# A change to a kernel

A Trainium2 kernel in raw Bass. Each change is traced through the code before it is run; then its result is given, and at the end why.

## The inputs

From the reference program:

~~~python
D_MODEL = 1024
BATCH = 1
SEQ = 512
DEPTH = 2
HGRN_HEADS = 4
HGRN_KEY = 128
HGRN_VAL = 128
HGRN_KW = HGRN_HEADS * HGRN_KEY
HGRN_VW = HGRN_HEADS * HGRN_VAL
HGRN_CHUNK = 64
POOL_WINDOWS = (2, 4, 8, 16)
POOL_GROUP = 128
POOL_WIDTH = POOL_GROUP * len(POOL_WINDOWS)
FOX_HEADS = 16
FOX_HEAD_DIM = 64
FOX_WIDTH = FOX_HEADS * FOX_HEAD_DIM
FOX_BLOCK = 128
EVEN_IN = 2 * HGRN_KW + 2 * HGRN_VW + 2 * POOL_WIDTH
EVEN_MIX = HGRN_VW + POOL_WIDTH
ODD_IN = 4 * FOX_WIDTH + FOX_HEADS
N_EVEN = (DEPTH + 1) // 2
N_ODD = DEPTH // 2
EPS = 1e-6
N_MIXERS = 3
CHUNK = 64
D_FF = 2816
LN_EPS = 1e-5
NORM_EPS = 1e-6
DN_ALPHA = (2 * DEPTH) ** 0.25
DN_BETA = (8 * DEPTH) ** -0.25
GLA_HEADS = 4
GLA_DK = D_MODEL // (2 * GLA_HEADS)
GLA_DV = D_MODEL // GLA_HEADS
GLA_KEY = GLA_HEADS * GLA_DK
GLA_VAL = GLA_HEADS * GLA_DV
GLA_RANK = 16
GLA_TAU = 16.0
GLA_SPLITS = (GLA_KEY, GLA_KEY, GLA_VAL, GLA_VAL, GLA_RANK)
RET_HEADS = 4
RET_DK = D_MODEL // RET_HEADS
ROPE_BASE = 10000.0
def setup_inputs(seed=0):
    out = dict(first_inputs(seed))
    for name, value in second_inputs(seed + 1).items():
        if name != "x":
            out[name + "_2"] = value
    return out
def setup_inputs(seed=0):
    import zlib
    import numpy as np
    out = dict(_drawn_inputs(seed))
    spreads = {}
    factors = {'hgrn_lb': 6.727,
     'hgrn_onorm_g': 6.816,
     'pool_scale': 7.462,
     'fox_qnorm_g': 8.0,
     'fox_knorm_g': 8.0,
     'gla_b_gate_2': 6.227,
     'gla_norm_g_2': 8.0,
     'ret_norm_g_2': 8.0}
    for name, (base, spread) in spreads.items():
        noise = np.random.default_rng([zlib.crc32(name.encode()), seed]).standard_normal(out[name].shape)
        drawn = base * np.exp(spread * noise) if base else spread * noise
        out[name] = __import__('jax').numpy.asarray(drawn.astype(out[name].dtype))
    for name, factor in factors.items():
        out[name] = (out[name] * factor).astype(out[name].dtype)
    return out
~~~

## The kernel

This version passes the check below. Parts that the changes do not touch are left out, as marked.

~~~python
from collections import defaultdict
from contextlib import ExitStack
import numpy as np
import concourse.bass as bass
from concourse import mybir
F32 = mybir.dt.float32
F32R = mybir.dt.float32r
BF16 = mybir.dt.bfloat16
I32 = mybir.dt.int32
ALU = mybir.AluOpType
ACT = mybir.ActivationFunctionType
AX = mybir.AxisListType.X
MULT, ADD, SUB, MAX, MIN = ALU.mult, ALU.add, ALU.subtract, ALU.max, ALU.min
P = 128
T = 512
NT = T // P
D = 1024
KD = D // P
# ... lines 19 to 22 left out
NH = 4
# ... lines 24 to 32 left out
    at, out = 0, {}
# ... lines 34 to 102 left out
AT = {p: n for n, p in enumerate(PIECES)}
def _slots():
    where, before, last = [], [], {}
# ... lines 106 to 121 left out
    def up(self):
        self.n += 1
        return self.k.sem(self.name), 1
    def at(self):
        return self.k.sem(self.name), self.n
# ... lines 127 to 131 left out
class K:
# ... lines 133 to 141 left out
    def up(self, name, key, step=1):
        self.count[signal(name)] += step
        self.table[name, key] = self.count[signal(name)]
        return self.sem(name), step
    def at(self, name, key):
        assert not self.known or (name, key) in self.known, (name, key)
        return self.sem(name), self.known.get((name, key), 1)
# ... lines 149 to 151 left out
        at, size = COLS[name]
# ... lines 153 to 157 left out
    def vc(self, name, j, n=1):
        return self.vcol[:, 0, self.vec[name] + j:self.vec[name] + j + n]
RING = 5
AR = 3
# ... lines 162 to 182 left out
        at = {"qf": 0, "vg": 1024, "ub": 2048}[what] + i * P
# ... lines 184 to 205 left out
    at = i * 256 + (P if what == "b" else 0)
    return columns(a["ffn_w_in_2"][l, w], at, at + DFF)
def sync_piece(k, n):
    if n >= SLOTS:
        k.nc.sync.wait_ge(*k.at("w_lo", n - SLOTS))
    for dst, src in halves(k, n):
        k.nc.sync.dma_start(dst, src).then_inc(*k.up(f"loaded{buffer(n)}", n, 16))
def gpsimd_gate(k, n):
    raw = k.w_raw[:, buffer(n), :].rearrange("p (c n) -> p c n", n=D)
    k.nc.gpsimd.wait_ge(*k.at(f"loaded{buffer(n)}", n))
    k.nc.gpsimd.wait_ge(*k.at("gate", PIECES[n][0]))
# ... lines 217 to 239 left out
    for kk in range(KD):
        project_step(k, n, kk, 0, b0)
        ins = project_step(k, n, kk, 1, b1)
    return ins
def project_one(k, n, c, b):
    for kk in range(KD):
        ins = project_step(k, n, kk, c, b)
# ... lines 247 to 251 left out
def project_half(k, S, n, half, banks):
    for kk in range(KD):
        if kk % 2 == 0:
            k.nc.tensor.wait_ge(*k.at("h_lo", (S, half, kk // 2)))
# ... lines 256 to 260 left out
    for kk in range(KD):
# ... lines 262 to 264 left out
        ins = k.nc.tensor.matmul(o, k.h_hi[:, kk, x], k.lo(n)[:, w], start=False, stop=kk == KD - 1)
    return ins
def flip(i, b):
    return b ^ 4 if i == 0 else b
# ... lines 269 to 273 left out
    t, half = OUTS[j]
# ... lines 275 to 278 left out
def tensor_out(k, n, ready, free, order=(0, 1), hi=None, lo=None):
# ... lines 280 to 287 left out
    for j in range(8):
        if j >= 4:
            pe.wait_ge(*k.at("acc", (n, j - 4)))
            out_part(k, n, j, order[0], True, False, hi, lo)
        ins = out_part(k, n, j, order[1], False, True, hi, lo)
        ins.then_inc(*(k.up("out", (n, j)) if j < 7 else k.up("used", n)))
def tensor_exit(k, B, n, ready, free, turn, free_turn, order=(0, 1), x=None, n0=None, ready0=(), x0=None):
# ... lines 295 to 313 left out
    for j in range(4, 8):
        pe.wait_ge(*k.at("acc", (n, j - 4)))
# ... lines 316 to 332 left out
def vector_out(k, n, j, alpha=False, bank=None):
    t, half = OUTS[j]
# ... lines 335 to 337 left out
        ins = k.nc.vector.scalar_tensor_tensor(dst, dst, ALPHA, b, MULT, ADD)
    else:
        ins = k.nc.vector.scalar_tensor_tensor(dst, b, 1.0, dst, MULT, ADD)
    ins.then_inc(*k.up("acc", (n, j)))
def evacuated(n):
    return [("acc", (n, 4 + j)) for j in range(4)]
# ... lines 344 to 350 left out
def tensor_turn_tile(k, B, t, turn):
    pe, half = k.nc.tensor, t // 2
    pe.wait_ge(*k.at(*turn(t)))
    for j in range(KD):
        if t == 2 and j % 2 == 0:
            pe.wait_ge(*k.at("h_lo", (B, 0, j // 2)))
        at = (j % 2) * 256 + (t % 2) * P
# ... lines 358 to 375 left out
def vector_features(k, B, half):
    ve, x = k.nc.vector, HALF[half]
# ... lines 378 to 384 left out
    for m in range(4):
        ve.wait_ge(*k.at("h_hi", (B, half, m)))
        ve.tensor_tensor(k.h_lo[:, 2 * m:2 * m + 2, x], k.bank[m][:].rearrange("p (c n) -> p c n", c=2),
                         k.h_hi[:, 2 * m:2 * m + 2, x].bitcast(F32), SUB).then_inc(*k.up("h_lo", (B, half, m)))
# ... lines 389 to 392 left out
def scalar_feature(k, B, half, m, gain, shift):
    sc, x = k.nc.scalar, HALF[half]
    if m % 2 == 0:
# ... lines 396 to 399 left out
        if m >= 2:
            sc.wait_ge(*k.at("h_lo", (B, half, m - 2)))
# ... lines 402 to 404 left out
    else:
        for j in (2 * m, 2 * m + 1):
            sc.wait_ge(*k.at("h_fv", (B, half, j)))
            sc.activation(k.h_hi[:, j, x], k.val[:, j % 4, x], ACT.Copy).then_inc(*k.up("h_hi", (B, half, j)))
def vector_feature(k, B, half, m, gain, shift):
    ve, x = k.nc.vector, HALF[half]
    if m % 2 == 1:
        ve.wait_ge(*k.at("turned", (B, half, 3)))
        for j in (2 * m, 2 * m + 1):
            if m >= 2:
                ve.wait_ge(*k.at("h_lo", (B, half, m - 2)))
# ... lines 416 to 418 left out
def vector_feature_rest(k, B, half, m):
    ve, x = k.nc.vector, HALF[half]
# ... lines 421 to 424 left out
        ins = ve.tensor_tensor(k.h_lo[:, j, x], k.val[:, j % 4, x], k.h_hi[:, j, x].bitcast(F32), SUB)
    ins.then_inc(*k.up("h_lo", (B, half, m)))
def scalar_modulated_tile(k, B, t, ready, rest):
# ... lines 428 to 432 left out
    sc.activation(rest, k.acc[:, t, :].rearrange("p (a b) -> p a b", a=2), ACT.Square, accum_out=x
# ... lines 434 to 442 left out
def vector_modulated(k, B):
    ve, col, l = k.nc.vector, k.col8[:, 0, :], MODULATED[B]
    ve.wait_ge(*k.at("mod", (l, "scale")))
    ve.tensor_scalar(col, k.mod[:, l, 8:16], 1.0, None, ADD).then_inc(*k.dve.up())
    ve.wait_ge(*k.dve.at())
    ve.tensor_tensor(col, col, k.vc("norm_g", l * 8, 8), MULT).then_inc(*k.up("col8", B))
def vector_stats(k, B, n, j):
    ve, s, t, half = k.nc.vector, k.stat[:, j // 2, :], j // 2, j % 2
    ve.wait_ge(*k.at("acc", (n, j)))
    ve.bn_stats(s[:, 6 * half:6 * half + 6], k.acc[:, t, half * T:(half + 1) * T]).then_inc(*k.dve.up())
def vector_norm_tile(k, B, t):
    ve, s, x = k.nc.vector, k.stat[:, t, :], k.acc[:, t, :]
# ... lines 455 to 461 left out
    ve.scalar_tensor_tensor(x, x, s[:, 14:15], k.lnb[:], MULT, ADD).then_inc(*k.up("norm", (B, t)))
# ... lines 463 to 473 left out
def vector_exit(k, B, n, alpha=False, between=None):
# ... lines 475 to 491 left out
    if between is not None:
# ... lines 493 to 495 left out
def gpsimd_norm(k, B, before):
    po = k.nc.gpsimd
    l, m = NORM[B]
    if before:
        po.wait_ge(*k.at(*before))
    po.dma_start(k.lng[:], k.a["ln_g_2"][l, m].partition_broadcast(P)).then_inc(*k.up("ln_rows", B, 16))
    po.dma_start(k.lnb[:], k.a["ln_b_2"][l, m].partition_broadcast(P)).then_inc(*k.up("ln_rows", B, 16))
MODULATED = {"even": 0, "odd": 1}
NORM = {"gla": (0, 0), "ffn01": (0, 1), "ffn10": (0, 2), "ret": (1, 0), "ffn11": (1, 1), "end": (1, 2)}
STREAM = {"even": lambda t: ("diag", ("even", t)), "odd": lambda t: ("diag", ("odd", t)),
          "ffn00": lambda t: ("acc", (AT["odd", "out", 3], 2 * t + 1)),
# ... lines 507 to 509 left out
LAST = {"odd": AT["even", "out", NH - 1], "ffn00": AT["odd", "out", 3], "gla": AT["ffn00", "o", ROUNDS - 1],
# ... lines 511 to 514 left out
HEAD = {S: [n for n, p in enumerate(PIECES) if p[0] == S][0:2]
        for S in ("even", "odd", "ffn00", "gla", "ffn01", "ffn10", "ret", "ffn11")}
# ... lines 517 to 520 left out
def tensor_ffn(k, stage):
# ... lines 522 to 524 left out
    pe.wait_ge(*k.at("acc", (LAST[stage], 5)))
    project_half(k, stage, n_a, 0, (4, 5))
    tensor_turn_tile(k, stage, 2, STREAM[stage])
    tensor_turn_tile(k, stage, 3, STREAM[stage])
    pe.wait_ge(*k.at("w_lo", n_b))
    pe.wait_ge(*k.at("acc", (LAST[stage], 7)))
# ... lines 531 to 533 left out
    for r in range(1, ROUNDS):
# ... lines 535 to 540 left out
        if r < ROUNDS - 1:
            hi, lo = ffn_oh(k, stage, r - 1)
            free = evacuated(AT[stage, "o", r - 2]) if r > 1 else [("f_h", (stage, 0, j // 2)) for j in range(4)]
# ... lines 544 to 546 left out
    tensor_exit(k, B, AT[stage, "o", r], [("oh_lo", (stage, r, 0)), ("oh_lo", (stage, r, 1))],
                evacuated(AT[stage, "o", r - 2]), STREAM.get(B), [("f_h", (stage, r, 0)), ("f_h", (stage, r, 1))],
# ... lines 549 to 574 left out
def scalar_next(k, n):
    if ffn_ring(n) is not None:
        scalar_piece(k, ffn_ring(n))
def vector_next(k, n):
    if ffn_ring(n) is not None:
        vector_piece(k, ffn_ring(n))
def vector_hidden(k, stage, r, s):
    ve, c = k.nc.vector, ffn_bank(r) + 2 * s
# ... lines 583 to 589 left out
    ve, B = k.nc.vector, FFN_NEXT[stage]
# ... lines 591 to 607 left out
def sync_final(k):
    for t in range(NT):
        k.nc.sync.wait_ge(*k.at("norm", ("end", t)))
        k.nc.sync.dma_start(k.a["out"].rearrange("b (t p) d -> t p (b d)", p=P)[t], k.acc[:, t, :]
                            ).then_inc(*k.up("stored", t, 16))
    k.nc.sync.wait_ge(*k.at("stored", NT - 1))
def gpsimd_ffn(k, stage):
    B = FFN_NEXT[stage]
    gpsimd_norm(k, B, ("norm", (stage, NT - 1)) if stage != "ffn00" else ("h_lo", ("ffn00", 1, 3)))
def sync_pieces(k, stages):
    for n, p in enumerate(PIECES):
        if p[0] in stages:
            sync_piece(k, n)
VECTORS = (("c", 8), ("ada_b", 48), ("norm_g", 16), ("lb", 12), ("onorm", 4), ("pool_scale", 4),
# ... lines 622 to 627 left out
def sync_vectors(k):
    sp, a = k.nc.sync, k.a
    src = {"c": a["c"].rearrange("b (j p) -> (b j) p", p=P),
           "ada_b": a["ada_b"].rearrange("l (j p) -> (l j) p", p=P),
# ... lines 632 to 639 left out
        at, n = k.vec[name], m.shape[0]
        sp.dma_start(k.vrow[at:at + n, 0, :], m).then_inc(*k.up("vec", 0, 16))
    for name, m in (("qnorm", a["fox_qnorm_g"]), ("knorm", a["fox_knorm_g"])):
        for half in range(2):
            at = k.vec[name]
            sp.dma_start(k.vrow[at:at + 1, 0, half * DH:(half + 1) * DH], m).then_inc(*k.up("vec", 0, 16))
    for m, at in ((a["ln_g_2"], 0), (a["ln_b_2"], 48)):
        sp.dma_start(k.vrow[at:at + 48, 1, :], m.rearrange("l m (j p) -> (l m j) p", p=P)
                     ).then_inc(*k.up("vec", 0, 16))
    for at in (0, 32, 64):
# ... lines 650 to 661 left out
def sync_start(k):
    sync_vectors(k)
    for n in range(FIRST):
        sync_first(k, n)
        if n == RING - 1:
            sync_piece(k, AT["even", "qf", 0])
            sync_piece(k, AT["even", "vg", 0])
def gpsimd_start(k):
    po = k.nc.gpsimd
    po.dma_start(k.acc[:], k.a["x"].rearrange("b (t p) d -> p (b t) d", p=P)).then_inc(*k.up("x", 0, 16))
    po.memset(k.eps[:, 0:1], EPS)
    po.memset(k.eps[:, 1:2], LN_EPS)
    po.memset(k.eps[:, 2:3], 1.0).then_inc(*k.up("eps", 0))
    po.wait_ge(*k.at("cond", 0))
# ... lines 676 to 678 left out
def gpsimd_first(k, n):
    po, x, w = k.nc.gpsimd, k.first_sum[:, n % RING, :], k.first_w[:, n % RING, :]
    w3 = w.rearrange("p (k n) -> p k n", n=256)
    po.wait_ge(*k.at(f"first{n % RING}", n))
    po.tensor_tensor(w3, w3, k.cond[:].unsqueeze(2).broadcast_to((P, KD, 256)), MULT).then_inc(*k.pool.up())
    for half in (1024, 512):
        po.wait_ge(*k.pool.at())
        po.tensor_tensor(w[:, 0:half], w[:, 0:half], w[:, half:2 * half], ADD).then_inc(*k.pool.up())
    po.wait_ge(*k.pool.at())
    po.wait_ge(*k.at("first_cols", n - RING))
    po.tensor_tensor(x, w[:, 0:256], w[:, 256:512], ADD).then_inc(*k.up("first_pool", n))
def vector_first(k, n):
    ve, x, w = k.nc.vector, k.first_sum[:, n % RING, :], k.first_w[:, n % RING, :]
# ... lines 692 to 694 left out
    ve.tensor_scalar(x, w[:, 0:256], k.cond[:, 0:1], None, MULT).then_inc(*k.dve.up())
    for kk in range(1, KD):
        ve.wait_ge(*k.dve.at())
        ins = ve.scalar_tensor_tensor(x, w[:, kk * 256:(kk + 1) * 256], k.cond[:, kk:kk + 1], x, MULT, ADD)
        ins.then_inc(*(k.dve.up() if kk < KD - 1 else k.up("first_rows", n)))
def tensor_first(k, n, b):
    pe = k.nc.tensor
    if by_tensor(n):
        pe.wait_ge(*k.at(f"first{n % RING}", n))
        for c in range(2):
            o = k.bank[b][:, 2 * n + c:2 * n + c + 1]
            for kk in range(KD):
                w = slice(kk * 256 + c * P, kk * 256 + (c + 1) * P)
                ins = pe.matmul(o, k.first_w[:, n % RING, w], k.cond[:, kk:kk + 1], start=kk == 0, stop=kk == KD - 1)
    else:
        pe.wait_ge(*k.at("first_pool" if by_gpsimd(n) else "first_rows", n))
        for c in range(2):
            o = k.bank[b][:, 2 * n + c:2 * n + c + 1]
            ins = pe.matmul(o, k.first_sum[:, n % RING, c * P:(c + 1) * P], k.ones[:, 0:1], start=True, stop=True)
    ins.then_inc(*k.up("first_cols", n))
def vector_bias(k, n0, n1, b, what):
    cols = slice(2 * n0, 2 * n1)
    k.nc.vector.wait_ge(*k.at("first_cols", n1 - 1))
    k.nc.vector.tensor_tensor(k.mod[:, 0, cols], k.bank[b][:, cols], k.vc("ada_b", 2 * n0, 2 * (n1 - n0)), ADD
                              ).then_inc(*k.up("mod", (0, what)))
def tensor_start(k):
# ... lines 721 to 724 left out
        ins = pe.transpose(k.bank[0][:, g * P:(g + 1) * P], k.vrow[:, g, :], k.ident)
    ins.then_inc(*k.up("vec_turned", 0))
    pe.wait_ge(*k.at("cond", 0))
# ... lines 728 to 730 left out
    tensor_turn_tile(k, "even", 0, STREAM["even"])
    tensor_turn_tile(k, "even", 1, STREAM["even"])
def scalar_start(k):
# ... lines 734 to 739 left out
    sc.activation(k.sg[:], k.vc("c", 0, 8), ACT.Exp, scale=-1.0).then_inc(*k.up("sg", 0))
# ... lines 741 to 743 left out
    for t in range(NT):
        scalar_modulated_tile(k, "even", t, ("x", 0) if t == 0 else None, k.val[:, 0:2, :])
    scalar_piece(k, AT["even", "qf", 0])
    sc.wait_ge(*k.at("col8", "even"))
    scalar_features(k, "even", 0)
    scalar_features(k, "even", 1)
    scalar_piece(k, AT["even", "vg", 0])
def vector_lower(k):
    ve = k.nc.vector
    x = [k.vc("lb", 4 * r, 4) for r in range(3)]
# ... lines 754 to 758 left out
        ins = ve.tensor_tensor(k.lbt[:, 4 * r:4 * r + 4], x[r], k.lb[:], SUB)
    ins.then_inc(*k.up("lb_max", 0))
def vector_lower_sum(k):
    ve = k.nc.vector
    ve.wait_ge(*k.at("lb_exp", 0))
    ve.tensor_tensor(k.lb[:], k.lbt[:, 0:4], k.lbt[:, 4:8], ADD).then_inc(*k.dve.up())
    ve.wait_ge(*k.dve.at())
    ve.tensor_tensor(k.lb[:], k.lb[:], k.lbt[:, 8:12], ADD).then_inc(*k.dve.up())
# ... lines 767 to 772 left out
    ve.tensor_scalar(k.oml[:], k.lb[:], -1.0, 1.0, MULT, ADD).then_inc(*k.up("lower", 0))
def vector_start(k):
    ve = k.nc.vector
# ... lines 776 to 780 left out
    ve.tensor_scalar(k.sg[:], k.sg[:], 1.0, None, ADD).then_inc(*k.dve.up())
# ... lines 782 to 784 left out
    ve.tensor_tensor(k.cond[:], k.vc("c", 0, 8), k.sg[:], MULT).then_inc(*k.up("cond", 0))
    vector_lower_sum(k)
    ve.wait_ge(*k.at("cond", 0))
# ... lines 788 to 791 left out
    vector_modulated(k, "even")
    for t in range(NT):
        vector_modulated_tile(k, "even", t)
# ... lines 795 to 797 left out
    vector_piece(k, AT["even", "qf", 0])
    vector_features(k, "even", 0)
    vector_features(k, "even", 1)
    vector_piece(k, AT["even", "vg", 0])
def even_pieces(i):
    late = i == NH - 1
    return (AT["even", "qf", i], AT["even", "vg", i], AT["even", "ub", i],
            AT["even", "out", i - 1] if 0 < i < NH - 1 else None, late)
def even_mod(i):
    return (1, {NH - 2: "scale", NH - 1: "gate"}.get(i, i))
def sync_ada(k, i, j):
    n = i * 6 + j
    sp = k.nc.sync
    if n >= AR:
        sp.wait_ge(*k.at("ada", n - AR))
    else:
        sp.wait_ge(*k.at("first_pool", FIRST - 1))
    m = k.a["ada_w"][1].rearrange("(k p) n -> p k n", p=P)[:, :, i * 768 + j * P:i * 768 + (j + 1) * P]
    sp.dma_start(k.ada_raw[:, n % AR, :].rearrange("p (k n) -> p k n", n=P), m).then_inc(*k.up(f"ada_in{n % AR}", n, 16))
# ... lines 817 to 841 stand in the diff
    for x in (k.s_qs, k.s_ks, k.s_u, k.e_ST):
        po.memset(x[:], 0.0).then_inc(*k.up("e_zero", 0))
    for i in range(NH):
        n_qf, n_vg, n_ub, n_out, late = even_pieces(i)
        po.wait_ge(*(k.at("e_pool", i - 1) if i else k.at("spreaded", (0, 1))))
# ... lines 847 to 854 stand in the diff
            gpsimd_gate(k, AT["even", "out", NH - 2])
            gpsimd_gate(k, AT["even", "out", NH - 1])
def level_views(k, n):
    h, z = LEVELS[n], n % 2
    q3, k3, c3, d3, E3, qs3, ks3 = (x.rearrange("p (b n) -> p b n", n=2 * h) for x in (
        k.s_q[:], k.s_key[:], k.s_cum[:], k.s_d[:, z, :], k.s_E[:, z, :], k.s_qs[:, z, :], k.s_ks[:, z, :]))
    return q3, k3, c3, d3, E3, qs3, ks3, slice(0, h), slice(h, 2 * h)
def gpsimd_level(k, i, n):
    h = LEVELS[n]
    po, (q3, k3, c3, d3, E3, qs3, ks3, lo_, hi_) = k.nc.gpsimd, level_views(k, n)
    if n == 0:
        po.wait_ge(*k.at("e_kend", i))
    elif n >= 2:
        po.wait_ge(*k.at("e_exp_lo", (i, n - 2)))
    po.tensor_tensor(d3, c3, c3[:, :, h - 1:h].broadcast_to((P, T // (2 * h), 2 * h)), SUB
# ... lines 870 to 878 left out
    ve, (q3, k3, c3, d3, E3, qs3, ks3, lo_, hi_) = k.nc.vector, level_views(k, n)
# ... lines 880 to 885 left out
def vector_keep_level(k, i, m):
    ve = k.nc.vector
    ve.wait_ge(*k.at("e_diag", (i, m)))
    if m:
        ve.wait_ge(*k.at("e_keep", (i, m - 1)))
    mask = k.ident if m == 0 else k.const("level", (m - 1) * P, P)
    vector_keep(k, k.e_ST[:], mask, flip(i, 6 + m % 2)).then_inc(*k.up("e_keep", (i, m)))
def tensor_even_values(k, n, half, bk):
    for t in (2 * half, 2 * half + 1):
        ins = project_tokens(k, n, k.bank[bk[2]][:, t * P:(t + 1) * P], t, 0, P)
    if half == 1:
        ins.then_inc(*k.up("e_v_done", 0))
    for kk in range(KD):
        ins = half_step(k, n, kk, 1, bk[3], half)
    return ins
def tensor_even(k):
    pe, S = k.nc.tensor, "even"
    for i in range(NH):
        n_qf, n_vg, n_ub, n_out, late = even_pieces(i)
        bk = [flip(i, b) for b in range(8)]
        pe.wait_ge(*k.at("w_lo", n_qf))
        if i == 0:
            project_half(k, S, n_qf, 0, (bk[0], bk[1]))
            tensor_turn_tile(k, S, 2, STREAM[S])
            tensor_turn_tile(k, S, 3, STREAM[S])
            pe.wait_ge(*k.at("w_lo", n_vg))
            pe.wait_ge(*k.at("mod", (0, "scale")))
            tensor_even_values(k, n_vg, 0, bk)
            project_half(k, S, n_qf, 1, (bk[0], bk[1])).then_inc(*k.up("used", n_qf))
            for n in range(BY_COLUMNS, FIRST):
                tensor_first(k, n, 3)
            tensor_even_values(k, n_vg, 1, bk).then_inc(*k.up("used", n_vg))
            tensor_spread(k, 0, (0, 1), [("h_lo", (S, 1, 3))] * 2)
        else:
            pe.wait_ge(*k.at("e_gb", i - 1))
            project_pair(k, n_qf, 0, 1).then_inc(*k.up("used", n_qf))
            pe.wait_ge(*k.at("w_lo", n_vg))
            pe.wait_ge(*k.at("e_rs", i - 1))
# ... lines 924 to 926 left out
            pe.wait_ge(*k.at("mod", even_mod(i - 1)))
            project_one(k, n_vg, 1, 3).then_inc(*k.up("used", n_vg))
        pe.wait_ge(*k.at("e_ex", i))
        pe.wait_ge(*k.at("mod", even_mod(i - 1) if i else (0, "gate")))
        tensor_cross(k, k.s_q0, k.s_kend, k.s_ex, bk[6], bk[7]).then_inc(*k.up("e_cross", i))
        if n_out is not None:
            free = [("e_gb", 0)] * 2 if i == 1 else evacuated(n_out - 4)[0:2]
            tensor_out(k, n_out, [("oh_lo", (S, i - 1, 1)), ("oh_lo", (S, i - 1, 0))],
                       free + [("e_cross_copied", i)] * 2, order=(1, 0))
        pe.wait_ge(*k.at("w_lo", n_ub))
        pe.wait_ge(*k.at("e_q", i))
        for m in range(KD):
            if m == 0:
                pe.wait_ge(*(k.at("acc", (n_out, 6)) if n_out is not None else k.at("e_cross_copied", i)))
                tensor_diag(k, k.s_key, k.s_q, bk[6]).then_inc(*k.up("e_diag", (i, 0)))
            else:
                pe.wait_ge(*k.at("e_level", (i, m - 1)))
                if m >= 2:
                    pe.wait_ge(*k.at("e_keep", (i, m - 2)))
                elif n_out is not None:
# ... lines 947 to 952 stand in the diff
        pe.wait_ge(*k.at("e_v_copied", i))
        pe.wait_ge(*k.at("e_keep", (i, KD - 1)))
        tensor_values(k, bk[2], k.s_v, 0, k.e_ST).then_inc(*k.up("e_values", i))
        pe.wait_ge(*k.at("e_pw", i))
        pe.wait_ge(*k.at("e_pooled", i))
        pe.matmul(k.bank[bk[0]][:], k.s_pw, k.s_qs[:, 0, :], start=True, stop=True).then_inc(*k.up("e_pool", i))
        pe.wait_ge(*k.at("e_ga", i))
        pe.wait_ge(*k.at("e_sq", i))
        pe.matmul(k.bank[bk[3]][:], k.ones, k.s_qs[:, 1, :], start=True, stop=True).then_inc(*k.up("e_sum", i))
# ... lines 962 to 976 stand in the diff
    sc.wait_ge(*k.at("first_cols", FIRST - 1))
    for i in range(NH):
        n_qf, n_vg, n_ub, n_out, late = even_pieces(i)
        f, lb, oml = k.s_kend[:], k.lb[:, i:i + 1], k.oml[:, i:i + 1]
        bank = [k.bank[flip(i, b)][:] for b in range(8)]
        if i:
            scalar_piece(k, n_vg)
        if n_out is not None:
            scalar_piece(k, n_out)
        sc.wait_ge(*k.at("used", n_qf))
        if i:
            sc.wait_ge(*k.at("e_cross", i - 1))
        sc.activation(f, bank[1], ACT.Exp, scale=-1.0).then_inc(*k.act.up())
# ... lines 990 to 1005 left out
        scalar_piece(k, n_ub)
        sc.wait_ge(*k.at("e_cross", i))
        sc.wait_ge(*k.at("e_zero", 0))
        scalar_cross(k, k.e_ST[:], flip(i, 6), flip(i, 7)).then_inc(*k.up("e_cross_copied", i))
        if not late:
            scalar_piece(k, AT[S, "qf", i + 1])
        for n in range(len(LEVELS)):
            scalar_level(k, i, n)
        sc.wait_ge(*k.at("used", n_ub))
# ... lines 1015 to 1022 left out
        if late:
# ... lines 1024 to 1027 left out
        sc.activation(rs, bank[3], ACT.Ln, scale=1.0 / P, bias=k.eps[:, 0:1]).then_inc(*k.act.up())
# ... lines 1029 to 1039 left out
    for t in range(3):
        scalar_modulated_tile(k, "odd", t, ("acc", (n, 2 * t + 1)), k.s_E[:])
    sc.wait_ge(*k.at("col8", "odd"))
    scalar_features(k, "odd", 0)
    scalar_modulated_tile(k, "odd", 3, ("acc", (n, 7)), k.s_E[:])
    scalar_features(k, "odd", 1)
def vector_even(k):
    ve, S = k.nc.vector, "even"
    for i in range(NH):
        n_qf, n_vg, n_ub, n_out, late = even_pieces(i)
        f = k.s_kend[:]
        bank = [k.bank[flip(i, b)][:] for b in range(8)]
        if i:
            vector_piece(k, n_vg)
        if n_out is not None:
            vector_piece(k, n_out)
        if i == 0:
            vector_bias(k, BY_COLUMNS, FIRST, 3, "gate")
            ve.wait_ge(*k.at("mod", (0, "gate")))
        ve.wait_ge(*k.at("e_f", i))
        ve.tensor_scalar(k.s_key[:], f, k.noml[:, i:i + 1], k.oml[:, i:i + 1], MULT, ADD).then_inc(*k.up("e_key", i))
# ... lines 1061 to 1063 left out
        ve.tensor_tensor_scan(k.s_cum[:], k.const("reset128"), f, 0.0, MULT, ADD).then_inc(*k.up("e_cum", i))
        cum4 = tile_view(k.s_cum[:])
        ve.wait_ge(*k.at("e_cum", i))
        ve.tensor_tensor(tile_view(k.s_d[:, 0, :]), cum4[:, :, P - 1:P].broadcast_to((P, NT, P)), cum4, SUB
# ... lines 1068 to 1078 left out
        vector_piece(k, n_ub)
        if n_out is not None:
            for j in range(8):
                vector_out(k, n_out, j)
        if not late:
            vector_piece(k, AT[S, "qf", i + 1])
        ve.wait_ge(*k.at("e_zero", 0))
        vector_level(k, i, 0)
        for m in range(KD):
# ... lines 1088 to 1093 stand in the diff
            src, dst = k.s_u[:, n % 2, :], k.s_u[:, (n + 1) % 2, :]
            ve.scalar_tensor_tensor(dst[:, 16:16 + T], src[:, 16 - sh:16 - sh + T],
                                    k.const("pool_on", i * 4 + n, 1), src[:, 16:16 + T], MULT, ADD
                                    ).then_inc(*k.dve.up())
            ve.wait_ge(*k.dve.at())
        head = k.s_u[:, 0, 16:32]
        ve.tensor_tensor(head, head, k.const("pool_head", i * 16, 16), MULT).then_inc(*k.dve.up())
        ve.wait_ge(*k.dve.at())
        ve.scalar_tensor_tensor(k.s_qs[:, 0, :], k.s_u[:, 0, 16:16 + T], k.const("pool_w", i, 1), k.s_E[:, 0, :],
# ... lines 1103 to 1105 left out
        ve.scalar_tensor_tensor(k.s_ks[:, 0, :], bank[0], k.vc("pool_scale", i), k.s_ks[:, 0, :], MULT, MULT
                                ).then_inc(*k.up("e_gb", i))
        if late:
            vector_piece(k, AT[S, "out", i - 1])
            vector_piece(k, AT[S, "out", i])
            for j in range(8):
                vector_out(k, AT[S, "out", i - 1], j)
        rs = k.s_ks[:, 1, :]
        ve.wait_ge(*k.at("e_root", i))
        ve.scalar_tensor_tensor(rs, bank[2], k.vc("onorm", i), rs, MULT, MULT).then_inc(*k.up("e_rs", i))
        ve.wait_ge(*k.at("e_rs", i))
        ve.wait_ge(*k.at("e_ga", i))
# ... lines 1118 to 1126 stand in the diff
    n = AT[S, "out", NH - 1]
    for j in range(8):
        vector_out(k, n, j)
        if j % 2 == 1:
            vector_modulated_tile(k, "odd", j // 2)
        if j == 5:
            vector_features(k, "odd", 0)
    vector_features(k, "odd", 1)
# ... lines 1135 to 1179 left out
def tensor_spread(k, l, banks, free):
    pe = k.nc.tensor
    pe.wait_ge(*k.at("spread", l))
    for c in range(2):
        pe.wait_ge(*k.at(*free[c]))
        pe.matmul(k.bank[banks[c]][:], k.ones, k.val[:, c, :], start=True, stop=True).then_inc(*k.up("spreaded", (l, c)))
def vector_spread(k, l, B):
    ve = k.nc.vector
    v = k.val[:, 0:2, :].rearrange("p a (j n) -> p (a j) n", n=P)
    ve.wait_ge(*k.at("mod", (l, "gate")))
    ve.wait_ge(*k.at("h_lo", (B, 1, 3)))
    ve.tensor_tensor(v, k.ident.unsqueeze(1).broadcast_to((P, KD, P)),
                     k.mod[:, l, 16:24].unsqueeze(2).broadcast_to((P, KD, P)), MULT).then_inc(*k.up("spread", l))
def scalar_spread(k, l, banks, B, before=None):
# ... lines 1194 to 1196 left out
    for c in range(2):
        sc.wait_ge(*k.at("spreaded", (l, c)))
        sc.activation(k.gate[:, c * T:(c + 1) * T], k.bank[banks[c]][:], ACT.Copy).then_inc(*k.up("gate", B))
# ... lines 1200 to 1226 left out
def fill_free(what):
    w, i, x = what
    if w == "out":
        return ("acc", (AT["odd", "out", i], 4 * x + 3))
    return {"q": ("o_sq", (w, i, x)), "k": ("o_sq", (w, i, x)), "v": ("o_v_copied", (i, x)),
            "g": ("o_g_raw", (i, x))}[w]
def fillers(k):
    pe, S = k.nc.tensor, "odd"
    free = {0: ("o_v_copied", (0, 0)), 1: ("o_v_copied", (0, 1))}
    normed = None
    for fill in SLOT_FILL:
        for what in fill:
# ... lines 1239 to 1246 left out
            for m in range(KD):
                ins = tokens_step(k, n, x, m, b) if w == "v" else project_step(k, n, m, x, b)
                if m == KD - 1:
# ... lines 1250 to 1257 left out
def tokens_step(k, n, half, m, b):
    t = 2 * half + m // 4
    o, x = k.bank[b][:, (t % 2) * 256:(t % 2 + 1) * 256], slice(t * P, (t + 1) * P)
    for kk in (m % 4 * 2, m % 4 * 2 + 1):
        w = slice(kk * 256, kk * 256 + 256)
        k.nc.tensor.matmul(o, k.h_hi[:, kk, x], k.hi(n)[:, w], start=kk == 0, stop=False)
        k.nc.tensor.matmul(o, k.h_lo[:, kk, x], k.hi(n)[:, w], start=False, stop=False)
        ins = k.nc.tensor.matmul(o, k.h_hi[:, kk, x], k.lo(n)[:, w], start=False, stop=kk == KD - 1)
    return ins
def out_fillers(k, i, x, free, normed):
    pe, n = k.nc.tensor, AT["odd", "out", i]
# ... lines 1269 to 1272 left out
    for j in range(4 * x, 4 * x + 4):
# ... lines 1274 to 1278 left out
        else:
            pe.wait_ge(*k.at("acc", (n, j - 3)))
# ... lines 1281 to 1287 left out
        free[b] = ("acc", (n, j))
def tensor_head_norm(k, w, i, c, b):
    pe = k.nc.tensor
    pe.wait_ge(*k.at("o_sq", (w, i, c)))
    before = norm_before(w, i, c)
    if before:
        pe.wait_ge(*k.at("o_ln", before))
    if b == 7 and (w, i, c) == ("q", 3, 0):
        pe.wait_ge(*k.at("acc", (AT["odd", "out", 0], 5)))
# ... lines 1297 to 1300 left out
    at = NORMS.index((w, i, c))
# ... lines 1302 to 1308 left out
    before = norm_before(w, i, c)
# ... lines 1310 to 1314 left out
    before = norm_before(w, i, c)
# ... lines 1316 to 1321 left out
def vector_head_norm(k, w, i, c):
    ve = k.nc.vector
    dst, g = (k.o_qn, k.gq8[:, 0:1]) if w == "q" else (k.o_kn, k.vc("knorm", 0))
# ... lines 1325 to 1340 left out
        ins = pe.matmul(k.bank[2 + e][:, t * P:w], k.o_ident[:], k.o_mask[:], start=False, stop=True)
    ins.then_inc(*k.up("o_scores", (p, t)))
def vector_max(k, p, t):
    ve, w, m = k.nc.vector, (t + 1) * P, k.o_m[:, 2 * t:2 * t + 2]
# ... lines 1345 to 1354 left out
        ins = sc.activation(k.o_P[:, e, P_AT[t]:P_AT[t] + w], k.bank[2 + e][:, 0:w], ACT.Exp,
                            bias=k.o_m[:, 2 * t + e:2 * t + e + 1], accum_out=k.o_l[:, 2 * t + e:2 * t + e + 1])
    ins.then_inc(*k.up("o_exp", (p, t)))
def vector_scale(k, p, t):
    ve, w, l = k.nc.vector, (t + 1) * P, k.o_l[:, 2 * t:2 * t + 2]
# ... lines 1360 to 1364 left out
        ins = ve.tensor_scalar(x, x, l[:, e:e + 1], None, MULT)
# ... lines 1366 to 1373 left out
    at = 0
# ... lines 1375 to 1419 left out
def tensor_odd(k):
    pe, S = k.nc.tensor, "odd"
    n_q, n_k, n_v = (AT[S, w, 0] for w in "qkv")
    pe.wait_ge(*k.at("w_lo", n_q))
    pe.wait_ge(*k.at("acc", (LAST[S], 5)))
    project_half(k, S, n_q, 0, (4, 5))
    tensor_turn_tile(k, S, 2, STREAM[S])
    tensor_turn_tile(k, S, 3, STREAM[S])
    pe.wait_ge(*k.at("w_lo", n_k))
    pe.wait_ge(*k.at("acc", (LAST[S], 7)))
# ... lines 1430 to 1434 left out
    tensor_spread(k, 1, (0, 1), [("h_lo", (S, 1, 3))] * 2)
    pe.wait_ge(*k.at("w_lo", n_v))
    pe.wait_ge(*k.at("gate", S))
    for x, norms in enumerate(((("k", 0, 0), ("q", 0, 1)), (("k", 0, 1),))):
        for m in range(KD):
# ... lines 1440 to 1462 left out
    tensor_exit(k, "ffn00", n1, [("oh_lo", (S, 3, 0)), ("oh_lo", (S, 3, 1))],
                [("o_PT", (7, 4)), ("o_PT", (7, 3)), ("o_y", 7), ("acc", (AT[S, "out", 1], 7))], STREAM["ffn00"],
                [("o_g_raw", (3, 1)), ("o_exp", (7, 3))], x=odd_oh(k, 3), n0=n0,
                ready0=[("oh_lo", (S, 2, 0)), ("oh_lo", (S, 2, 1))], x0=odd_oh(k, 2))
def scalar_odd(k):
    sc, S = k.nc.scalar, "odd"
# ... lines 1469 to 1483 left out
    scalar_spread(k, 1, (0, 1), S, ("gated", AT["even", "out", NH - 1]))
# ... lines 1485 to 1565 left out
    ve = k.nc.vector
# ... lines 1567 to 1571 left out
        ve.tensor_tensor(lo[:, :, x:x + 16], k.narrow_raw[:, NARROW["odd"], :, :], hi[:, :, x:x + 16].bitcast(F32), SUB
                         ).then_inc(*k.up("narrow_lo", "odd"))
def vector_gates(k):
    ve = k.nc.vector
# ... lines 1576 to 1580 left out
    ve.tensor_tensor_scan(rest, tmp, lf, 0.0, MULT, ADD).then_inc(*k.dve.up())
# ... lines 1582 to 1594 left out
def vector_odd(k):
    ve, S = k.nc.vector, "odd"
    ve.tensor_scalar(k.gq8[:], k.vc("qnorm", 0), DH ** -0.5, None, MULT).then_inc(*k.dve.up())
# ... lines 1598 to 1663 left out
    ve = k.nc.vector
# ... lines 1665 to 1671 left out
        ins = k.nc.tensor.matmul(k.bank[b][:, o * P:(o + 1) * P], kend[:, j * P:(j + 1) * P], rhs,
                                 start=True, stop=True)
# ... lines 1674 to 1680 left out
        ins = k.nc.tensor.matmul(k.bank[b][:, j * P:(j + 1) * P], kk[:, j * P:(j + 1) * P],
                                 qq[:, j * P:(j + 1) * P], start=True, stop=True)
# ... lines 1683 to 1689 left out
        ins = k.nc.tensor.matmul(k.bank[b][:, j * P:T], v[:, j, c * P:(c + 1) * P],
                                 ST[:, j * 640:j * 640 + T - j * P], start=j == 0, stop=j == NT - 1)
# ... lines 1692 to 1696 left out
    ve = k.nc.vector
# ... lines 1698 to 1712 left out
    for kk in range(KD):
        ins = three(k, k.bank[b][:], hi[:, kk, :], lo[:, kk, :], k.h_hi[:, kk, :], k.h_lo[:, kk, :],
                    kk == 0, kk == KD - 1)
# ... lines 1716 to 1736 left out
        ins = project_tokens(k, n, o, t)
# ... lines 1738 to 1741 left out
def tensor_gla(k):
    pe, S = k.nc.tensor, "gla"
    for i in range(NH):
        n_qk, n_v, n_r, n_out, late = gla_pieces(i)
        b_o = gla_banks(i)
        pe.wait_ge(*k.at("w_lo", n_qk))
        if i == 0:
            pe.wait_ge(*k.at("acc", (LAST[S], 5)))
# ... lines 1750 to 1753 left out
            pe.wait_ge(*k.at("acc", (LAST[S], 7)))
# ... lines 1755 to 1778 left out
        if n_out is not None:
            pe.wait_ge(*k.at("acc", (n_out, 5)))
        tensor_cross(k, k.g_q0, k.g_kend, k.g_ex, 4, 5).then_inc(*k.up("g_cross", i))
        if n_out is not None:
            pe.wait_ge(*k.at("acc", (n_out, 7)))
# ... lines 1784 to 1804 left out
def scalar_gla(k):
    sc, S = k.nc.scalar, "gla"
# ... lines 1807 to 1809 left out
    for i in range(NH):
        n_qk, n_v, n_r, n_out, late = gla_pieces(i)
# ... lines 1812 to 1815 left out
        if n_out is not None:
            scalar_piece(k, n_out)
# ... lines 1818 to 1822 left out
        sc.activation(k.g_x[:], k.bank[2][:], ACT.Identity, bias=k.vc("b_gate", i)).then_inc(*k.up("g_x", i))
# ... lines 1824 to 1845 left out
        if not late:
# ... lines 1847 to 1860 left out
        if late:
# ... lines 1862 to 1875 left out
def vector_gla(k):
    ve, S = k.nc.vector, "gla"
    ve.wait_ge(*k.at("used", LAST[S]))
    ve.memset(k.g_ST[:], 0.0).then_inc(*k.up("g_zero", 0))
    for i in range(NH):
        n_qk, n_v, n_r, n_out, late = gla_pieces(i)
# ... lines 1882 to 1884 left out
        if n_out is not None:
            vector_piece(k, n_out)
# ... lines 1887 to 1892 left out
        ve.tensor_tensor_scan(k.g_c64[:], k.const("reset64"), k.g_l[:], 0.0, MULT, ADD).then_inc(*k.dve.up())
        ve.tensor_tensor_scan(k.g_c128[:], k.const("reset128"), k.g_l[:], 0.0, MULT, ADD).then_inc(*k.up("g_cum", i))
# ... lines 1895 to 1908 left out
        ve.tensor_tensor(tile_view(k.g_d[:, 0, :], 64), c8[:, :, 63:64].broadcast_to((P, 8, 64)), c8, SUB
                         ).then_inc(*k.up("g_d", (i, 0)))
        ve.tensor_tensor(tile_view(k.g_d[:, 1, :]), c4[:, :, P - 1:P].broadcast_to((P, NT, P)), c4, SUB
# ... lines 1912 to 1917 left out
        if n_out is not None:
            for j in range(8):
                vector_out(k, n_out, j, i == 1)
        vector_piece(k, AT[S, "out", i - 1] if late else AT[S, "qk", i + 1])
# ... lines 1922 to 1931 left out
        if late:
# ... lines 1933 to 1936 left out
        for c in range(2):
            ve.scalar_tensor_tensor(k.g_sq[:, c, :], k.bank[b_o + c][:], k.vc("gla_g", c), k.g_rs[:], MULT, MULT
# ... lines 1939 to 1946 left out
def gpsimd_gla(k):
    po, S = k.nc.gpsimd, "gla"
    for i in range(NH):
        po.wait_ge(*(k.at("g_gate", i - 1) if i else k.at("norm", (S, NT - 1))))
        po.dma_start(k.g_wg[:], k.a["gla_w_gate_2"][0][:, i * P:(i + 1) * P]).then_inc(*k.up("g_wg", i, 16))
# ... lines 1952 to 1957 left out
    pe, S = k.nc.tensor, "ret"
# ... lines 1959 to 1964 left out
def tensor_ret(k):
    pe, S = k.nc.tensor, "ret"
    for i in range(NH):
        n_q, n_k, n_va, n_vb, n_ga, n_gb, n_oa, n_ob = ret_pieces(i)
        pe.wait_ge(*k.at("w_lo", n_q))
        if i == 0:
            pe.wait_ge(*k.at("acc", (LAST[S], 5)))
            project_half(k, S, n_q, 0, (4, 5))
            tensor_turn_tile(k, S, 2, STREAM[S])
            tensor_turn_tile(k, S, 3, STREAM[S])
            pe.wait_ge(*k.at("w_lo", n_k))
            pe.wait_ge(*k.at("acc", (LAST[S], 7)))
# ... lines 1977 to 1986 left out
        if i:
            tensor_out(k, n_oa, [("oh_lo", (S, i - 1, 0)), ("oh_lo", (S, i - 1, 1))],
                       [("oh_lo", (S, i - 1, c)) for c in range(4)])
            tensor_out(k, n_ob, [("oh_lo", (S, i - 1, 2)), ("oh_lo", (S, i - 1, 3))], evacuated(n_oa),
                       hi=k.o2_hi, lo=k.o2_lo)
        for half, n in enumerate((n_va, n_vb)):
            pe.wait_ge(*k.at("w_lo", n))
            for t in range(NT):
                b = 4 + 2 * half + t // 2
                if i and t % 2 == 0:
                    pe.wait_ge(*k.at("acc", (n_ob, b)))
                ins = project_tokens(k, n, k.bank[flip(i, b)][:, (t % 2) * 256:(t % 2 + 1) * 256], t)
# ... lines 1999 to 2001 left out
        for half, n in enumerate((n_ga, n_gb)):
            pe.wait_ge(*k.at("w_lo", n))
            pe.wait_ge(*k.at("r_rot", (i, half)))
            for t in range(NT):
                b = 2 * half + t // 2
                ins = project_tokens(k, n, k.bank[flip(i, b)][:, (t % 2) * 256:(t % 2 + 1) * 256], t)
# ... lines 2008 to 2010 left out
        for j in range(NT):
# ... lines 2012 to 2014 left out
            for c in range(2):
                ins = pe.matmul(k.bank[flip(i, 4 + j)][:, 0:w], k.kr[:, c, j * P:(j + 1) * P], k.qr[:, c, j * P:T],
                                start=c == 0, stop=c == 1)
            ins.then_inc(*k.up("r_scores", (i, j)))
        for q in range(NT):
# ... lines 2020 to 2022 left out
            for j in range(q + 1):
                ins = pe.matmul(k.bank[flip(i, q)][:], k.r_ST[:, j, (q - j) * P:(q - j + 1) * P], k.r_v[:, j, :],
# ... lines 2025 to 2029 left out
    tensor_exit(k, "ffn11", n_ob, [("oh_lo", (S, i, 2)), ("oh_lo", (S, i, 3))], [("oh_lo", (S, i, c)) for c in range(4)],
                STREAM["ffn11"], [("r_norm", (i, 3))], x=(k.o2_hi, k.o2_lo), n0=n_oa,
                ready0=[("oh_lo", (S, i, 0)), ("oh_lo", (S, i, 1))], x0=(k.oh_hi, k.oh_lo))
def scalar_ret_out(k, i):
    sc, S = k.nc.scalar, "ret"
# ... lines 2035 to 2043 left out
def scalar_ret(k):
    sc, S = k.nc.scalar, "ret"
    sc.wait_ge(*k.at("h_lo", (S, 1, 3)))
# ... lines 2047 to 2051 left out
    for i in range(NH):
# ... lines 2053 to 2059 left out
        for half, n in enumerate((n_va, n_vb)):
            scalar_piece(k, n + 1)
            for c in range(2):
                sc.wait_ge(*k.at(*(("r_half", n) if c == 0 else ("used", n))))
                sc.activation(k.r_v[:, 2 * c:2 * c + 2, half * 256:half * 256 + 256],
                              k.bank[flip(i, 4 + 2 * half + c)][:].rearrange("p (t n) -> p t n", n=256), ACT.Copy
                              ).then_inc(*k.up("r_v_copied", (i, half, c)))
        for half, n in enumerate((n_ga, n_gb)):
            if n + 1 < len(PIECES):
                scalar_piece(k, n + 1)
            for c in range(2):
# ... lines 2071 to 2073 left out
                sc.activation(k.r_g[:, 2 * c:2 * c + 2, half * 256:half * 256 + 256],
                              k.bank[flip(i, 2 * half + c)][:].rearrange("p (t n) -> p t n", n=256), ACT.Silu
# ... lines 2076 to 2092 left out
def vector_rotate(k, i, dst, b, half):
    ve, x1, x2, t = k.nc.vector, k.bank[b][:], k.bank[b + 1][:], k.val
# ... lines 2095 to 2101 left out
    ve.tensor_tensor(dst[:, 1, :], dst[:, 1, :], t[:, 1, :], ADD).then_inc(*k.up("r_rot", (i, half)))
def vector_ret(k):
    ve, S = k.nc.vector, "ret"
    ve.wait_ge(*k.at("r_tables", 0))
    for i in range(NH):
# ... lines 2107 to 2112 left out
        vector_rotate(k, i, k.qr, flip(i, 0), 0)
# ... lines 2114 to 2118 left out
        vector_rotate(k, i, k.kr, flip(i, 2), 1)
# ... lines 2120 to 2127 left out
        for j in range(NT):
# ... lines 2129 to 2132 left out
            ve.tensor_tensor(k.r_ST[:, j, 0:w], k.bank[flip(i, 4 + j)][:, 0:w], k.dec[:, i, 0:w], MULT
                             ).then_inc(*k.up("r_S", (i, j)))
        for q in range(NT):
            s, x = k.stat[:, q, :], k.val[:, q % 2, :]
            ve.wait_ge(*k.at("r_values", (i, q)))
            ve.bn_stats(s[:, 0:6], k.bank[flip(i, q)][:]).then_inc(*k.dve.up())
# ... lines 2139 to 2141 left out
            ve.tensor_scalar(x, k.bank[flip(i, q)][:], s[:, 12:13], s[:, 14:15], SUB, MULT).then_inc(*k.up("r_norm", (i, q)))
# ... lines 2143 to 2153 left out
def tiles(k):
    sb = k.sb
    k.psum = k.ctx.enter_context(k.nc.psum_tensor("psum", [P, 8, T], F32))
    k.bank = [k.psum[:, b, :] for b in range(8)]
    k.acc = sb("acc", [P, NT, D])
    k.h_hi, k.h_lo = sb("h_hi", [P, KD, T], F32R), sb("h_lo", [P, KD, T], F32R)
# ... lines 2160 to 2165 left out
    k.col8 = sb("col8", [P, 2, KD])
    k.val = sb("val", [P, 4, T])
    k.stat = sb("stat", [P, NT, 24])
    k.narrow_raw = sb("narrow_raw", [P, 2, KD, 16])
# ... lines 2170 to 2172 left out
    k.cond, k.sg = sb("cond", [P, 8]), sb("sg", [P, 8])
    k.mod = sb("mod", [P, 2, 24])
    k.diag4 = k.val[:, 3, :].rearrange("p (t n) -> p t n", n=P)
    k.vrow = k.val[:, 0, 0:2 * P].rearrange("p (g n) -> p g n", n=P)
    k.ident, k.ones = k.const("ident"), k.const("ones")
    k.vec, at = {}, 0
    for name, n in (("c", 8), ("ada_b", 48), ("norm_g", 16), ("lb", 12), ("onorm", 4), ("pool_scale", 4),
# ... lines 2180 to 2182 left out
    with ExitStack() as c:
        k.gate = sb("gate", [P, D], ctx=c)
        with ExitStack() as c2:
            k.first_w = sb("ada_first", [P, RING, KD * 256], ctx=c2)
            k.first_sum = sb("first_sum", [P, RING, 256], ctx=c2)
        with ExitStack() as c2:
            k.ada_raw = sb("ada_raw", [P, AR, 1024], ctx=c2)
            k.s_q, k.s_key, k.s_cum = (sb(n, [P, T], ctx=c2) for n in ("e_q", "e_key", "e_cum"))
            k.s_v = sb("e_v", [P, NT, P], ctx=c2)
            k.s_ga, k.s_ex = k.val[:, 1, :], k.val[:, 0, 0:3 * P].rearrange("p (a n) -> p a n", n=P)
            k.s_u = sb("e_u", [P, 2, 16 + T], ctx=c2)
            k.s_d, k.s_E = sb("e_d", [P, 2, T], ctx=c2), sb("e_E", [P, 2, T], ctx=c2)
            k.s_qs, k.s_ks = sb("e_qs", [P, 2, T], ctx=c2), sb("e_ks", [P, 2, T], ctx=c2)
            k.s_q0, k.s_kend = sb("e_q0", [P, T], ctx=c2), sb("e_kend", [P, T], ctx=c2)
# ... lines 2197 to 2203 stand in the diff
            k.o_v = [sb(n, [P, NT, 256], ctx=c2) for n in ("o_v0", "o_v1")]
            k.o_P, k.o_PT = sb("o_P", [P, 2, 1280], ctx=c2), sb("o_PT", [P, 2, 1280], ctx=c2)
            k.o_sel, k.o_rows = sb("o_sel", [80, FOX_H, P], BF16, c2), sb("o_rows", [80, T], BF16, c2)
            k.o_ident, k.o_mask = sb("o_ident", [P, P], BF16, c2), sb("o_mask", [P, P], BF16, c2)
            k.o_m, k.o_l = sb("o_m", [P, 8], ctx=c2), sb("o_l", [P, 8], ctx=c2)
            k.o_oh_hi, k.o_oh_lo = sb("o_oh_hi", [P, 2, T], F32R, c2), sb("o_oh_lo", [P, 2, T], F32R, c2)
            k.o_sq, k.o_rs = k.val[:, 2, :], k.val[:, 3, :]
            k.o_part = [k.o_PT[0:80, 0, 256 * x:256 * x + 256].bitcast(BF16) for x in range(2)]
# ... lines 2212 to 2219 left out
    with ExitStack() as c2:
# ... lines 2221 to 2224 left out
        k.g_v, k.g_r = sb("g_v", [P, NT, 256], ctx=c2), k.val[:, 1:3, :]
# ... lines 2226 to 2228 left out
        k.g_ex, k.g_edge = k.val[:, 0, 0:3 * P].rearrange("p (a n) -> p a n", n=P), sb("g_edge", [P, NT], ctx=c2)
        k.g_ST = sb("g_ST", [P, NT * 640], ctx=c2)
        k.g_sq, k.g_rs = k.g_d, k.g_x
    with ExitStack() as c2:
        k.cos, k.dec = sb("r_cos", [P, T], ctx=c2), sb("r_dec", [P, NH, T], ctx=c2)
        k.sin, k.ng = k.val[:, 3, :], k.val[:, 2, :]
# ... lines 2235 to 2248 left out
_INS = ["x", "c", "norm_g", "ada_w", "ada_b", "hgrn_lb", "even_w_in", "hgrn_onorm_g", "pool_w", "pool_scale",
# ... lines 2250 to 2268 left out
~~~

## The check

Each version is built for the chip and then run in the instruction-level simulator with its race detector on. The run must end, and the outputs must be finite and agree with the reference within bounds. A version can fail by a data race, a semaphore race, a deadlock, NaN or inf, wrong values, a read of memory that it has not written, or a refusal by the build. The simulator fills memory that was never written with NaN and refuses most reads of bytes that still belong to an earlier tile.

## Change 1, to the kernel above

~~~diff
--- before.py
+++ after.py
@@ -817,25 +817,25 @@
 def sync_even(k):
     for i in range(NH):
         n_qf, n_vg, n_ub, n_out, late = even_pieces(i)
-        for n in range(n_qf if i else n_ub, n_ub + 1):
+        for n in range(n_qf + 1 if i else n_ub, n_ub + 1):
             sync_piece(k, n)
         for j in range(6):
+            if j == AR and not late:
+                sync_piece(k, AT["even", "qf", i + 1])
             sync_ada(k, i, j)
     sync_piece(k, AT["even", "out", NH - 2])
     sync_piece(k, AT["even", "out", NH - 1])
-def gpsimd_ada(k, i, j):
-    po, n = k.nc.gpsimd, i * 6 + j
-    w = k.ada_raw[:, n % AR, :]
-    w3 = w.rearrange("p (k n) -> p k n", n=P)
-    po.wait_ge(*k.at(f"ada_in{n % AR}", n))
-    po.tensor_tensor(w3, w3, k.cond[:].unsqueeze(2).broadcast_to((P, KD, P)), MULT).then_inc(*k.pool.up())
-    for half in (512, 256):
-        po.wait_ge(*k.pool.at())
-        po.tensor_tensor(w[:, 0:half], w[:, 0:half], w[:, half:2 * half], ADD).then_inc(*k.pool.up())
-    po.wait_ge(*k.pool.at())
-    if j == 0:
-        po.wait_ge(*(k.at("ada_cols", i - 1) if i else k.at("h_lo", ("even", 1, 3))))
-    po.tensor_tensor(k.ada_sum[:, j, :], w[:, 0:P], w[:, P:2 * P], ADD).then_inc(*k.up("ada", n))
+def tensor_ada(k, i, j, b):
+    pe, n = k.nc.tensor, i * 6 + j
+    pe.wait_ge(*k.at(f"ada_in{n % AR}", n))
+    for kk in range(KD):
+        ins = pe.matmul(k.bank[b][:, j:j + 1], k.ada_raw[:, n % AR, kk * P:(kk + 1) * P], k.cond[:, kk:kk + 1],
+                        start=kk == 0, stop=kk == KD - 1)
+    ins.then_inc(*k.up("ada", n))
+def vector_ada(k, i):
+    k.nc.vector.wait_ge(*k.at("ada", i * 6 + 5))
+    k.nc.vector.tensor_tensor(k.mod[:, 1, i * 6:i * 6 + 6], k.bank[flip(i, 5)][:, 0:6], k.vc("ada_b", 24 + i * 6, 6),
+                              ADD).then_inc(*k.up("mod", even_mod(i)))
 def gpsimd_even(k):
     po = k.nc.gpsimd
     po.wait_ge(*k.at("first_cols", FIRST - 1))
@@ -847,8 +847,6 @@
         po.dma_start(k.s_pw, k.a["pool_w"][0][i]).then_inc(*k.up("e_pw", i, 16))
         if n_out is not None:
             gpsimd_gate(k, n_out)
-        for j in range(6):
-            gpsimd_ada(k, i, j)
         for n in range(len(LEVELS)):
             gpsimd_level(k, i, n)
         if late:
@@ -947,6 +945,10 @@
                     pe.wait_ge(*k.at("acc", (n_out, 7)))
                 z = (m - 1) % 2
                 tensor_diag(k, k.s_ks[:, z, :], k.s_qs[:, z, :], bk[6 + m % 2]).then_inc(*k.up("e_diag", (i, m)))
+            if m == 0:
+                pe.wait_ge(*(k.at("acc", (n_out, 5)) if n_out is not None else k.at("gate", S)))
+            if m < 6:
+                tensor_ada(k, i, m, bk[5])
             project_step(k, n_ub, m, 0, bk[0])
             ins = project_step(k, n_ub, m, 1, bk[1])
         ins.then_inc(*k.up("used", n_ub))
@@ -962,15 +964,11 @@
         if late:
             n = AT[S, "out", i - 1]
             tensor_out(k, n, [("oh_lo", (S, i - 1, 1)), ("oh_lo", (S, i - 1, 0))],
-                       [("e_cross_copied", i)] * 2 + [("e_keep", (i, KD - 2)), ("e_keep", (i, KD - 1))], order=(1, 0))
-            pe.wait_ge(*k.at("acc", (n, 7)))
-        pe.wait_ge(*k.at("ada", i * 6 + 5))
-        for j in range(6):
-            ins = pe.matmul(k.bank[bk[7]][:, j:j + 1], k.ada_sum[:, j, :], k.ones[:, 0:1], start=True, stop=True)
-        ins.then_inc(*k.up("ada_cols", i))
+                       [("e_cross_copied", i), ("mod", even_mod(i)), ("e_keep", (i, KD - 2)), ("e_keep", (i, KD - 1))],
+                       order=(1, 0))
     n = AT[S, "out", NH - 1]
     tensor_exit(k, "odd", n, [("oh_lo", (S, NH - 1, 1)), ("oh_lo", (S, NH - 1, 0))],
-                evacuated(AT[S, "out", NH - 2])[0:3] + [("mod", (1, "gate"))], STREAM["odd"], [("e_rs", NH - 1)],
+                evacuated(AT[S, "out", NH - 2]), STREAM["odd"], [("e_rs", NH - 1)],
                 order=(1, 0))
 def scalar_even(k):
     sc, S = k.nc.scalar, "even"
@@ -1088,6 +1086,7 @@
             if m + 1 < len(LEVELS):
                 vector_level(k, i, m + 1)
             vector_keep_level(k, i, m)
+        vector_ada(k, i)
         ve.wait_ge(*k.at("e_u", i))
         for n in range(4):
             sh = 2 ** n
@@ -1118,9 +1117,6 @@
         ve.tensor_tensor(k.s_ga, k.s_ga, rs, MULT).then_inc(*k.up("e_out", i))
         vector_split(k, 1, k.s_ks[:, 0, :], (S, i, 1))
         vector_split(k, 0, k.s_ga, (S, i, 0))
-        ve.wait_ge(*k.at("ada_cols", i))
-        ve.tensor_tensor(k.mod[:, 1, i * 6:i * 6 + 6], bank[7][:, 0:6], k.vc("ada_b", 24 + i * 6, 6), ADD
-                         ).then_inc(*k.up("mod", even_mod(i)))
     vector_modulated(k, "odd")
     vector_piece(k, HEAD["odd"][0])
     vector_piece(k, HEAD["odd"][1])
@@ -2197,7 +2193,6 @@
             k.s_edge = sb("e_edge", [P, NT], ctx=c2)
             k.e_ST = sb("e_ST", [P, NT * 640], ctx=c2)
             k.s_pw = k.val[:, 0, 3 * P:T]
-            k.ada_sum = k.val[:, 2:4, :].rearrange("p a (j n) -> p (a j) n", n=P)
         with ExitStack() as c2:
             k.gq8 = sb("o_gq8", [P, 1], ctx=c2)
             k.o_qn, k.o_kn, k.o_g = (sb(n, [P, 2, T], ctx=c2) for n in ("o_qn", "o_kn", "o_g"))
~~~

### Trace

1. The hunks in order.
- `sync_even` moves `qf` of head i+1 to just before `sync_ada(k, i, 3)`.
- `gpsimd_ada` is replaced by `tensor_ada` (PE, `ada_raw`, `cond`, bank `bk[5]`, semaphore `ada`) and `vector_ada` (same bank, columns 0:6, into `mod`).
- `gpsimd_even` loses its ada loop.
- `tensor_even` gains a wait at m = 0 and one `tensor_ada` for m < 6.
- The late `tensor_out` gets a new free list. The `ada_sum` matmuls into `bk[7]`, `ada_cols` and `wait acc (n,7)` go, and `tensor_exit` takes all four `evacuated` entries.
- `vector_even` calls `vector_ada` after the level loop, and its tail block goes.
- `tiles` drops `ada_sum`.

2. Is the arithmetic the same? `sync_ada` lays out the slot as `(k n)` with n = 128, so `ada_raw[:, slot, kk*128:(kk+1)*128]` is a [128,128] stationary operand for contraction block kk. The moving operand `cond[:, kk:kk+1]` is [128,1]. Eight matmuls give one [128,1] column j. The old path summed kk on gpsimd and partitions by `ones`; the result is equal up to rounding. All operands are F32 in SBUF, and `tensor_first` multiplies `first_w` by `cond` with the same operand kinds. The bias slice starts at 24 + 6i, unchanged. `vector_ada` has one PSUM input and one SBUF input, which the Trainium skill allows.

3. Does `start` for column j+1 harm column j in the same bank? The skill's PSUM page says that the first matmul clears bits, not data, over the bank. Each column ends with kk = 7 before the next starts, and the matmuls between (`tensor_diag` to `bk[6]`/`bk[7]`, `project_step` to `bk[0]`/`bk[1]`) go to other banks. No column is accumulated after its bits are cleared.

4. Is `bk[5]` free at each head?
- i = 0: `flip(0,5)` = 1. Bank 1 was the spread target; `scalar_spread` copies it to `gate` with `up("gate", B)` twice. The key holds the second count, so `at("gate", S)` covers c = 1.
- i = 1: bank 5. `tensor_out` wrote it, and `acc (n_out,5)` is its evacuation. Earlier use as `bk[1]` of head 0 is covered by `e_gb 0` in the free list.
- i = 2: likewise `acc (n_out,5)`. Before that `tensor_out` overwrites bank 5, which `vector_ada(1)` read; PE has waited on `mod even_mod(1)` before `project_one`.
- i = 3: `n_out` is None, so the wait is only on the long-past `gate`. The last user of bank 5 is `vector_ada(2)`, and PE waited on `mod even_mod(2)` in the same head. Closed.

5. Who overwrites the bank after the columns? At i = 1 `project_pair(k, n_qf, 0, 1)` writes bank 1, read by `vector_ada(0)`. It waits on `e_gb (0)`, which the Vector queue issues after `vector_ada(0)`; the skill calls that queue strict FIFO, and pool instructions with waits sit between. Late `tensor_out` lists `("mod", even_mod(3))` second, matching bank 5. Bank 4 gets `e_cross_copied`, its last output from head 2 being evacuated before PE passed `acc (n_out,7)`. In `tensor_exit` bank 7 now waits on `acc (out2, 7)`, which replaces both the removed wait and the old mod entry.

6. Can the rings lock? `AR` = 3. In head i, j = 0..2 wait on `ada` of head i-1, columns 3..5, already done in that head's m = 3..5. Then `qf(i+1)` is issued, then j = 3..5 wait on columns 0..2 of head i, from PE at m = 0..2. `vector_piece(qf i+1)` precedes `vector_level(k, i, 0)`, and PE at m = 1 needs `e_level (i,0)`. With `qf` after all six loads, load 5 would need column 2, column 2 needs `e_level (i,1)`, and that needs `qf`. The placement at j == AR breaks that cycle, since loads 0..2 need nothing of head i. `qf(i+1)` waits on `w_lo (n - SLOTS)`, an earlier piece; pieces up to `ub(i)` are converted before the levels. The value of `SLOTS` is not printed.

7. Do later loads starve? Sync then issues `vg(i+1)` and the rest after load 5 of head i, needing column 2 only; their consumers belong to head i+1. At i = 3 the two `out` pieces follow load 5 and are converted after the level loop. The range `n_qf + 1` for i >= 1 skips exactly the piece already issued, so none is loaded twice.

8. Semaphores. `ada` now has PE as its sole incrementer, in order n = 0..23. A slot's DMA waits on `ada (n - AR)`, after the last matmul reading that slot and after PE's wait on the previous `ada_in`. `mod` stays on Vector: (0,gate), then (1,0), (1,1), scale, gate, in program order. No printed line still names `ada_cols`.

9. Does the earlier `mod` weaken a wait? It no longer implies that the splits of head i-1 finished. PE's `project_one` to bank 3 at i = 2 needs the sum bank read by the Ln; `e_rs (i-1)` precedes it and covers that. At i = 1 banks 3 and 2 were read by the keeps, before `vector_ada`. For `tensor_cross` at i = 1, banks 6 and 7 are covered by `e_rs (0)`. `tensor_out` has its own `oh_lo` waits.

10. Does gpsimd run too far ahead without the `ada_cols` wait? Level 0 waits on `e_kend (i)`, downstream of scalar's wait on `used n_qf`, which PE raises in head i after `e_gb (i-1)`. The old gpsimd bound adds nothing for these buffers. `pool` counters follow program order.

11. Could `wait gate` at i = 0, m = 0 hang? Scalar must run `scalar_spread(k, 0, ...)` before its wait on `used n_ub`. That call is in a left-out line, in scalar's head body or elsewhere; the printed lines neither place it late nor early. Vector's input to it, `mod (0,gate)`, comes at the start of head 0, and PE issues `tensor_spread` before the loop, so nothing printed forces a cycle.

12. Later aliasing: `ada_raw` shares space with odd-stage tiles. Vector enters `vector_odd` after waiting `ada 23`, and PE's own reads precede its odd work. `val[:, 2:4]` only loses a user.

13. Weighing: no certain fault appears. The riskiest access is the `bk[5]` write at i = 3, closed by `mod even_mod(i - 1)`; the residual doubt is the unseen place of `scalar_spread`. The forecast is that the version passes, with a hang as the next most likely outcome.

Verdict before the run: it passes the check (chance of passing: 82 in 100).

### Result

The version passed the check. It also gave the right result on a Trainium2 chip.

## Why change 1 passed

A near version deadlocked:

~~~text
DeadlockException: Deadlock detected!
simulate(): machine quiescent with 46 timeline(s) still parked — deadlock:
  core 0 I-103: parked on SemWait { wait: SyncWait { sync_type: semaphore, id: 117, ant_name: Some("s_ada"), wait_mode: sem_ge_imm, wait_value: Some(2), wait_reg: None }, receive_overhead_ns: 0 }
  core 0 I-1340: parked on SemWait { wait: SyncWait { sync_type: semaphore, id: 152, ant_name: Some("s_e_level"), wait_mode: sem_ge_imm, wait_value: Some(1), wait_reg: None }, receive_overhead_ns: 29 }
[cut]
~~~

From that version to this one:

~~~diff
--- before.py
+++ after.py
@@ -818,7 +818,9 @@
     for i in range(NH):
         n_qf, n_vg, n_ub, n_out, late = even_pieces(i)
-        for n in range(n_qf if i else n_ub, n_ub + 1):
+        for n in range(n_qf + 1 if i else n_ub, n_ub + 1):
             sync_piece(k, n)
         for j in range(6):
+            if j == AR and not late:
+                sync_piece(k, AT["even", "qf", i + 1])
             sync_ada(k, i, j)
     sync_piece(k, AT["even", "out", NH - 2])
~~~

The place most likely to break is the circle between Sync's loads and PE's columns. A column j of `tensor_ada` now runs in trip m = j, and for m >= 1 that trip first waits on `e_level` (i, m - 1). Vector calls `vector_piece(k, AT[S, "qf", i + 1])` before `vector_level(k, i, 0)`, so the levels need that piece loaded. With AR = 3, load j >= 3 waits on `ada` of column j - 3.

In the near version the six loads came before the next head's `qf`. Load 3 needs column 0, which needs no level. Load 4 needs column 1 (`ada` value 2), column 1 needs `e_level` value 1, and that needs the piece behind load 4. The message shows these two waits: I-103 on `s_ada` for 2 and I-1340 on `s_e_level` for 1, likely Sync and PE in head 0.

`if j == AR and not late:` issues `qf` before load 3. Loads 0 to 2 need at most columns 3 to 5 of the previous head, so the circle is open, and `n_qf + 1` stops a second load. Bank reuse holds through `acc (n_out, 5)`, `("mod", even_mod(i))` and `e_gb`. The deciding order comes from the code and the message. The chip result was right as well.

The trace in hindsight. Step 6 decided it: it found the circle through `vector_piece` and `e_level` and the line that opens it. Step 6 argued from load 5 and column 2; the run stopped one load sooner, at load 4, whose wait is `ada` value 2, column 1. Both waits lie in the same circle.

The result settles for this build the doubt of step 11, that `scalar_spread` might come too late for the `gate` wait, and that of step 6, the unprinted `SLOTS`. Both rested on left-out lines. Step 12's sharing of `ada_raw` with later tiles also rests partly on unprinted allocations; the run raised no race there.

To carry over. When work moves to an engine whose later steps depend on a weight piece, check each ring load that waits on that work against the piece's place in the same load queue, starting with the first load that reuses a slot.
